# A change to a kernel

A Trainium2 kernel in raw Bass. Each change is traced through the code before it is run; then its result is given, and at the end why.

## The inputs

From the reference program:

~~~python
D_MODEL = 1024
BATCH = 1
SEQ = 256
DEPTH = 2
CHUNK = 64
HEAD_DIM = 64
SWA_HEADS = 8
SWA_KV_HEADS = 2
SWA_GROUP = SWA_HEADS // SWA_KV_HEADS
SWA_WINDOW = 128
SWA_WIN_CHUNKS = (SWA_WINDOW + CHUNK - 1) // CHUNK
RWKV_HEADS = 4
RWKV_W_RANK = 64
RWKV_A_RANK = 64
RWKV_G_RANK = 128
RWKV_GN_EPS = 64e-5
FOX_HEADS = 4
FOX_BLOCK = 128
DSA_HEADS = 4
IDX_HEADS = 4
IDX_DIM = 64
DSA_TOPK_MAX = 256
DSA_BLOCK = 128
D_FF = 2816
N_EXPERTS = 8
TOP_K = 2
D_FF_EXPERT = 1408
N_DENSE = (DEPTH + 1) // 2
N_MOE = DEPTH // 2
N_BRANCHES = 4
DN_ALPHA = (2 * DEPTH) ** 0.25
DN_BETA = (8 * DEPTH) ** -0.25
LN_EPS = 1e-5
ATTN_SCALE = HEAD_DIM ** -0.5
IDX_SCALE = IDX_DIM ** -0.5
IDX_W_SCALE = IDX_HEADS ** -0.5
SWA_Q = SWA_HEADS * HEAD_DIM
SWA_KV = SWA_KV_HEADS * HEAD_DIM
RWKV_W = RWKV_HEADS * HEAD_DIM
FOX_W = FOX_HEADS * HEAD_DIM
DSA_W = DSA_HEADS * HEAD_DIM
MIX_WIDTHS = (SWA_Q, RWKV_W, FOX_W, DSA_W)
MIX_WIDTH = SWA_Q + RWKV_W + FOX_W + DSA_W
D_IN = sum(IN_GROUPS)
def setup_inputs(seed=0):
    out = dict(first_inputs(seed))
    for name, value in second_inputs(seed + 1).items():
        if name != "x":
            out[name + "_2"] = value
    return out
def setup_inputs(seed=0):
    import zlib
    import numpy as np
    out = dict(_drawn_inputs(seed))
    spreads = {}
    factors = {'swa_sinks': 8.0,
     'rwkv_w_up': 8.0,
     'rwkv_a0': 7.995,
     'rwkv_k_k': 8.0,
     'rwkv_k_a': 3.975,
     'rwkv_gn_g': 4.98,
     'rwkv_gn_b': 7.933,
     'gate_bias': 3.769,
     'router_b': 4.769,
     'b_mod_2': 2.89,
     'norm_mix_2': 8.0,
     'moba_q_norm_2': 8.0,
     'moba_k_norm_2': 8.0,
     'moba_out_norm_2': 8.0,
     'diff_q_norm_2': 8.0,
     'diff_k_norm_2': 8.0,
     'diff_lambda_2': 4.545,
     'diff_subln_2': 8.0,
     'norm_ffn_2': 7.114}
    for name, (base, spread) in spreads.items():
        noise = np.random.default_rng([zlib.crc32(name.encode()), seed]).standard_normal(out[name].shape)
        drawn = base * np.exp(spread * noise) if base else spread * noise
        out[name] = __import__('jax').numpy.asarray(drawn.astype(out[name].dtype))
    for name, factor in factors.items():
        out[name] = (out[name] * factor).astype(out[name].dtype)
    return out
~~~

## The kernel

This version passes the check below. Parts that the changes do not touch are left out, as marked.

~~~python
from contextlib import ExitStack, contextmanager
import math
import numpy as np
import concourse.bass as bass
from concourse import mybir
F32 = mybir.dt.float32
U32 = mybir.dt.uint32
I32 = mybir.dt.int32
ALU = mybir.AluOpType
ACT = mybir.ActivationFunctionType
AX = mybir.AxisListType.X
P = 128
D = 1024
KT = D // P
SEQ = 256
NT = SEQ // P
DEPTH = 2
# ... lines 18 to 20 left out
FF = 1408
UNIT_FF = 256
FT = FF // P
# ... lines 24 to 29 stand in the diff
TWO_PI_B = float(np.floor((2 * math.pi - TWO_PI_A) * 2.0 ** 21) / 2.0 ** 21)
TWO_PI_C = 2 * math.pi - TWO_PI_A - TWO_PI_B
# ... lines 32 to 42 left out
SLOTS = 6
SLOT = 2048
UNIT = 256
MOD_HOME = {("ffn1", 0): 0, ("ffn2", 0): 1}
PACK = 3 * P
KEYS = [(0, P), (P, SEQ)]
MOD_UNITS = 6 * D // UNIT
# ... lines 50 to 52 left out
HEAD_GAINS = {"moba_q": "moba_q_norm_2", "moba_k": "moba_k_norm_2", "diff_q": "diff_q_norm_2",
# ... lines 54 to 57 left out
class Signals:
# ... lines 59 to 62 left out
        self.turn = None
    def sem(self, kind):
        if kind not in self.sems:
            self.sems[kind] = self.ctx.enter_context(self.nc.semaphore(kind))
        return self.sems[kind]
    def made(self, kind, *key, by=1):
        self.count[kind] = self.count.get(kind, 0) + by
        self.value[(kind, key)] = (self.count[kind], self.turn is not None)
        return self.sem(kind), by
    def also(self, kind, *key):
        self.value[(kind, key)] = (self.count[kind], self.turn is not None)
    def credit(self, kind):
        return self.known.per_turn[kind] if self.known and kind in CREDITED else 0
    def ready(self, kind, *key, back=0):
        value, looped = self.known.value[(kind, key)] if self.known else (1, False)
        if looped:
            step = self.known.per_turn[kind]
            return self.sem(kind), self.turn * step + (value + self.credit(kind) - back * step)
        return self.sem(kind), value
    @contextmanager
    def turns(self, eng, n, inner=None):
        before = dict(self.count)
        with eng.Fori(0, n) as turn:
            if inner is None:
                self.turn = turn
                yield turn
            else:
                with eng.Fori(0, inner) as place:
                    self.turn = turn * inner + place
                    yield place
        self.turn = None
        for kind, c in self.count.items():
            if c > before.get(kind, 0):
                self.per_turn[kind] = c - before.get(kind, 0)
def build(nc, a, out, known):
    with ExitStack() as ctx:
        S = Signals(nc, ctx, known)
        made, ready = S.made, S.ready
        def sb(name, shape, dt=F32):
            return ctx.enter_context(nc.sbuf_tensor(name, shape, dt))
        ring = sb("ring", [P, SLOTS, SLOT])
        x = sb("x", [P, NT, D])
        xT = sb("xT", [P, KT, SEQ])
        oT = sb("oT", [P, 10, SEQ])
# ... lines 107 to 111 left out
        router = sb("router", [P, KT, N_EXP])
# ... lines 113 to 115 left out
        ident = sb("ident", [P, P])
# ... lines 117 to 126 left out
        small = sb("small", [P, 256])
# ... lines 128 to 131 left out
        ARENA = 27700
        arena = sb("arena", [P, ARENA])
        psum = ctx.enter_context(nc.psum_tensor("psum", [P, 8, 512], F32))
        top = [0]
        def view(*shape, parts=P, at=None):
            n = int(np.prod(shape))
            o = top[0] if at is None else at
            if at is None:
                top[0] += n
            assert o + n <= ARENA, (o, n)
            v = arena[0:parts, o:o + n]
            names = "abcde"[:len(shape)]
            if len(shape) > 1:
                v = v.rearrange("p (%s) -> p %s" % (" ".join(names), " ".join(names)),
                                **{k: s for k, s in zip(names, shape)})
            return v
# ... lines 148 to 163 left out
        Wp, Wi, av, gv, sq, kp = [view(2, SEQ) for _ in range(6)]
# ... lines 165 to 175 left out
        top[0] = branch_end
# ... lines 177 to 183 left out
        top[0] = 0
        wb_last = view(5, D)
        prod = view(2, 2, 512)
        mergedT = view(KT, SEQ, at=10 * D)
# ... lines 188 to 202 stand in the diff
        logit = small[:, 32:48].rearrange("p (t e) -> p t e", t=NT)
        top8 = small[:, 48:64].rearrange("p (t e) -> p t e", t=NT)
# ... lines 205 to 211 stand in the diff
        m8 = small[:, 144:152]
        ss16, rt16, ri16 = [small[:, 152 + 16 * i:168 + 16 * i] for i in range(3)]
# ... lines 214 to 219 left out
        top[0] = 2560
# ... lines 221 to 235 left out
        top[0] = ARENA - 3 * SLOT - MOD_UNITS * UNIT
# ... lines 237 to 256 left out
        def kview(w):
            return w.rearrange("(k p) c -> p k c", p=P)
# ... lines 259 to 287 left out
        def dense_units(name, w1, w3, w2):
            for s in range(FFN_STEPS):
# ... lines 290 to 301 stand in the diff
        for l in range(DEPTH):
            segments += [("in2", l), ("out2", l), ("ffn2", l)]
# ... lines 304 to 307 left out
        def slot_of():
            n = [0]
            def take():
                n[0] += 1
                return (n[0] - 1) % SLOTS
            return take
        def barrier_of(eng):
            n = [0]
            def come():
                n[0] += 1
                eng.drain()
                eng.sem_inc(S.sem("phase_over"), 1)
                eng.wait_ge(S.sem("phase_over"), 4 * n[0])
            return come
        block = ctx.enter_context(nc.Block())
# ... lines 323 to 325 left out
        def _(sp):
            take = slot_of()
# ... lines 328 to 362 stand in the diff
                        load(unit, parts)
            for t in range(NT):
                sp.wait_ge(*ready("dve", "acc", "ffn2", DEPTH - 1, t))
                sp.dma_start(out[0, t * P:(t + 1) * P, :], x[:, t, :]).then_inc(S.sem("stored"), 16)
            sp.wait_ge(S.sem("stored"), 16 * NT)
        @block.gpsimd
        def _(pool):
            barrier = barrier_of(pool)
            def step(ins, *key):
                ins.then_inc(*made("pool", *key))
                pool.wait_ge(S.sem("pool"), S.count["pool"])
# ... lines 374 to 456 left out
            for kind in CREDITED:
                if known:
                    pool.sem_inc(S.sem(kind), known.per_turn[kind])
            for b in range(N_BARRIERS):
                barrier()
# ... lines 462 to 469 stand in the diff
                    turn_tables(0)
# ... lines 471 to 476 left out
        def _(act):
            barrier = barrier_of(act)
            def step(ins, *key):
                ins.then_inc(*made("act", *key))
            def two(v):
                return v.rearrange("p (a b) -> p a b", a=2)
            def dma(dst, src):
                act.dma_start(dst, src).then_inc(*made("param", by=16))
# ... lines 485 to 488 left out
            def keep_mod_rows(l):
                act.wait_ge(*ready("pe_job", "mod_rows", l, 0))
                step(act.copy(mod_rows[0:97, 0:4, :].rearrange("p c f -> p (c f)"),
                              psum[0:97, 2:4, :].rearrange("p b f -> p (b f)")), "mod_kept", l)
                act.wait_ge(*ready("pe_job", "mod_rows", l, 1))
                step(act.copy(mod_rows[0:97, 4:6, :].rearrange("p c f -> p (c f)"), psum[0:97, 1, :]), "mod_kept", l)
                act.wait_ge(*ready("act", "mod_kept", l))
                for g in range(4):
                    act.dma_start(mod_turned[12 * g:12 * g + 12, :], mod_rows[32 * g:32 * g + 1]
                                  .rearrange("o c (s f) -> o (c s) f", f=P)).then_inc(*made("mod_turned", l, by=16))
# ... lines 499 to 503 left out
            def dense(key):
                for s in range(FFN_STEPS):
                    act.wait_ge(*ready("pe_job", "h1", *key, s))
# ... lines 507 to 535 stand in the diff
                    gates_done[0] += 1
# ... lines 537 to 568 left out
            def turned(l, i):
# ... lines 570 to 605 left out
            for l in range(DEPTH):
# ... lines 607 to 700 left out
                if l == 0:
                    act.wait_ge(*ready("dve", "angles"))
# ... lines 703 to 709 stand in the diff
                    norm_root(1, "ln2", l)
# ... lines 711 to 713 left out
            def row_sum(which, l, t):
                act.wait_ge(*(ready("dve", "res", l, t) if which == "ffn" else ready("dve", "ln", "ln2", 1, t) if l == 0
# ... lines 716 to 792 left out
            for l in range(DEPTH):
# ... lines 794 to 879 left out
                warm_roots("ffn", l)
                row_sum("ffn", l, 0)
# ... lines 882 to 888 stand in the diff
            take = slot_of()
            def job(ins, *key):
                ins.then_inc(*made("pe_job", *key))
            def unit(*key):
                slot = take()
                pe.wait_ge(*ready("slot%d" % slot, "unit", *key))
# ... lines 895 to 897 left out
            def turn(src, tag, t, made_by=None):
# ... lines 899 to 958 left out
            def channel_tile(dst, w, c0, m, act_t=xT):
                for k in range(KT):
                    ins = pe.matmul(dst, w[:, k * 256 + c0:k * 256 + c0 + m], act_t[:, k, :],
                                    start=(k == 0), stop=(k == KT - 1))
                return ins
# ... lines 964 to 983 left out
            def first_step(key, hand_over):
                wt = [unit(key, w, 0) for w in ("w1", "w3")]
# ... lines 986 to 996 left out
            def dense(key, hand_over):
                first_step(key, hand_over)
                w2 = unit(key, "w2", 0)
                for s in range(1, FFN_STEPS):
                    for i, (w, what, eng) in enumerate((("w1", "silu", "act"), ("w3", "g", "dve"))):
# ... lines 1002 to 1004 left out
                        wt = unit(key, w, s)
# ... lines 1006 to 1009 left out
                    if s < FFN_STEPS - 1:
                        down(key, s - 1, w2)
                        w2 = unit(key, "w2", s)
# ... lines 1013 to 1017 left out
                down(key, last, w2_last, (0,))
                if key in MOD_HOME:
# ... lines 1020 to 1035 stand in the diff
                pe.matmul(psum[:, 5, 0:8], before[:], assigned[:, 0, :], start=True, stop=True)
                pe.matmul(psum[:, 5, 8:16], ones[:], assigned[:, 0, :], start=True, stop=False)
                pe.matmul(psum[:, 5, 8:16], before[:], assigned[:, 1, :], start=False, stop=True)
# ... lines 1039 to 1097 stand in the diff
                    for k2 in range(4):
# ... lines 1099 to 1588 left out
        def _(dve):
            barrier = barrier_of(dve)
            def step(ins, *key):
                ins.then_inc(*made("dve", *key))
                dve.wait_ge(S.sem("dve"), S.count["dve"])
            def xstep(ins, *key):
                ins.then_inc(*made("x_dve", *key))
                value = S.count["x_dve"] + S.credit("x_dve")
                dve.wait_ge(S.sem("x_dve"), S.turn * (known.per_turn["x_dve"] if known else 1) + value)
            def free(ins, *key):
                ins.then_inc(*made("dve", *key))
            def two(v):
                return v.rearrange("p (a b) -> p a b", a=2)
# ... lines 1602 to 1633 left out
            def dense(key):
# ... lines 1635 to 1645 left out
            def add_dense(seg, l, t):
                key = (seg, l)
                dve.wait_ge(*(ready("pe_job", "sum", *key) if t == 0 else ready("pe_job", "down", *key, FFN_STEPS - 1)))
                for h in range(2):
                    xh = x[:, t, h * 512:h * 512 + 512]
                    ys = psum[:, 4 + 2 * t + h, :]
                    if seg == "ffn1":
                        step(dve.scalar_tensor_tensor(out=xh, in0=xh, scalar=ALPHA, in1=ys, op0=ALU.mult,
                                                      op1=ALU.add), "acc", *key, t)
                    else:
# ... lines 1656 to 1673 stand in the diff
                                       .broadcast_to([P, NT, 2, N_EXP]),
                                       idxf[:, :, 0:2].unsqueeze(3).broadcast_to([P, NT, 2, N_EXP]), ALU.is_equal))
                step(dve.tensor_tensor(assigned[:], onehot[:, :, 0, :], onehot[:, :, 1, :], ALU.add), "assigned")
                dve.wait_ge(*ready("pe_job", "ranks"))
# ... lines 1678 to 1713 stand in the diff
                    step(dve.tensor_scalar(ang[:, 1, t * 8:t * 8 + 8], invf[:], ang[:, 0, t:t + 1], None, ALU.mult))
                for dst, quarter in ((1, 0.0), (2, 0.25)):
                    src = ang[:, 1, :] if dst == 1 else ang[:, 0, :]
                    if dst == 1:
                        step(dve.tensor_copy(ang[:, 0, :], ang[:, 1, :]))
                        src = ang[:, 0, :]
# ... lines 1720 to 1851 left out
            for l in range(DEPTH):
# ... lines 1853 to 1976 left out
                for qt, (k0, nk) in enumerate(KEYS):
# ... lines 1978 to 1989 left out
                    for rnd in range(TOPK // 8):
                        step(dve.max(m8, src))
                        step(dve.match_replace(picked[:, rnd % 2, 0:nk], m8, src, TAKEN))
                        src = picked[:, rnd % 2, 0:nk]
# ... lines 1994 to 2018 left out
                if l == 1:
                    for t in range(NT):
                        step(dve.tensor_scalar(acc[:, t, :], x[:, t, :], ALPHA, None, ALU.mult))
                    dve.wait_ge(*ready("pe_job", "router"))
# ... lines 2023 to 2030 left out
                    dve.wait_ge(*ready("act", "router_exp"))
# ... lines 2032 to 2038 stand in the diff
                    dve.wait_ge(*ready("rows", "ln2", 0))
# ... lines 2040 to 2169 left out
    _, known = program(arrays, None, bacc)
    nc, _ = program(arrays, known, bacc)
    r = run(nc, [arrays], core_ids=[0])
    return r.results[0]["out_0"]
~~~

## The check

Each version is built for the chip and then run in the instruction-level simulator with its race detector on. The run must end, and the outputs must be finite and agree with the reference within bounds. A version can fail by a data race, a semaphore race, a deadlock, NaN or inf, wrong values, a read of memory that it has not written, or a refusal by the build. The simulator fills memory that was never written with NaN and refuses most reads of bytes that still belong to an earlier tile.

## Change 1, to the kernel above

~~~diff
--- before.py
+++ after.py
@@ -24,6 +24,14 @@
 STEPS = (FT + 1) // 2
 FFN_STEPS = 2 * FF // UNIT_FF
 N_EXP = 8
+ROOM = 96
+GRP = 32
+SETS, SET = 2, 4
+GROUPS = SET * ROOM // GRP
+WIDE = SET * ROOM
+X_SLOTS, AHEAD = 11, 6
+BEFORE_MOE = DEPTH * (13 + 16 + 4) + 3 * FFN_STEPS
+BLOCKS = (FT + 1) // 2
 IN_SWA, IN_RWKV, IN_FOX, IN_DSA, IN_GATE = 0, 768, 1792, 2564, 3272
 TOPK = 64
 TWO_PI_A = 6.28125
@@ -188,15 +196,23 @@
         top[0] = 0
         sil = view(2, 512)
         gT = view(3, 512)
-        xgT, yb = view(KT, P), view(D)
-        gather, scatter, scatterT = view(NT, P), view(NT, P), view(NT, P)
-        acc = view(NT, D)
-        number, before = view(P), view(P)
-        number_i = view(P).bitcast(I32)
+        top[0] = 0
+        xgT, yb = view(KT, WIDE), view(2, 3, 512)
+        number, before = view(WIDE), view(P)
         onehot, ranked, assigned = view(NT, 2, N_EXP), view(NT, 2, N_EXP), view(NT, N_EXP)
-        rank, over, turn_of, slot1, found, found_slot, found_wt = [view(NT, 2) for _ in range(7)]
-        most, slot_now, wt_now, rounds = view(2), view(NT), view(NT), view(2)
-        rounds_i = view(2).bitcast(I32)
+        rank, over, code = [view(NT, 2) for _ in range(3)]
+        most, rounds, rounds_i = view(2), view(2), view(2).bitcast(I32)
+        xsil, other = view(3, 256), view(WIDE)
+        assert top[0] <= 8192
+        top[0] = 8192 + 672
+        hT, hx, acc, scatterT = view(FT, WIDE), view(2, 3, 256), view(NT, D), view(3, SEQ)
+        assert top[0] <= ARENA - 3 * SLOT - MOD_UNITS * UNIT + NT * D
+        top[0] = ARENA - 3 * SLOT - MOD_UNITS * UNIT + 2 * NT * D
+        x_slots = [view(SLOT) for _ in range(X_SLOTS - SLOTS - 2)]
+        gather, scatter = view(NT, WIDE), view(NT, WIDE)
+        number_i = scatter[:, 0, :].bitcast(I32)
+        x_slots = ([ring[:, (i + BEFORE_MOE) % SLOTS, :] for i in range(SLOTS)] + [oT[:, 0:8, :].rearrange("p a b -> p (a b)"),
+                                                            xT[:].rearrange("p a b -> p (a b)")] + x_slots)
         stat = small[:, 0:24].rearrange("p (t h s) -> p t h s", t=NT, h=2)
         mv = small[:, 24:28].rearrange("p (t s) -> p t s", t=NT)
         sd, rs = small[:, 28:30], small[:, 30:32]
@@ -205,7 +221,7 @@
         idx8 = small[:, 64:80].rearrange("p (t e) -> p t e", t=NT)
         idxf = small[:, 80:96].rearrange("p (t e) -> p t e", t=NT)
         wts = small[:, 96:100].rearrange("p (t e) -> p t e", t=NT)
-        e2, turn_no = small[:, 100:102], small[:, 102:103]
+        e2 = small[:, 100:102]
         comb, picks = small[:, 104:106], small[:, 106:110].rearrange("p (t e) -> p t e", t=NT)
         mx, nm, den, es, rc = [small[:, 208 + 8 * i:216 + 8 * i].rearrange("p (b q h) -> p b q h", b=2, q=NT)
                                for i in range(5)]
@@ -290,12 +306,29 @@
                 yield (name, "w1", s), [(0, UNIT_FF, kview(w1)[:, :, s * UNIT_FF:(s + 1) * UNIT_FF])]
                 yield (name, "w3", s), [(0, UNIT_FF, kview(w3)[:, :, s * UNIT_FF:(s + 1) * UNIT_FF])]
                 yield (name, "w2", s), [(None, D, kview(w2)[:, 2 * s:2 * s + 2, :])]
-        def ffn_units(name, w1, w3, w2):
-            for s in range(STEPS):
-                n = min(2, FT - 2 * s)
-                yield (name, "w1", s), [(0, n * P, kview(w1)[:, :, s * 256:s * 256 + n * P])]
-                yield (name, "w3", s), [(0, n * P, kview(w3)[:, :, s * 256:s * 256 + n * P])]
-                yield (name, "w2", s), [(None, D, kview(w2)[:, 2 * s:2 * s + n, :])]
+        def expert_units():
+            ks = [a[n][0].rearrange("e (k p) c -> p e k c", p=P) for n in ("exp_w1", "exp_w3")]
+            fs = a["exp_w2"][0].rearrange("e (f p) d -> p e f d", p=P)
+            for q in range(SETS):
+                es_ = slice(SET * q, SET * q + SET)
+                for c in range(BLOCKS - 1):
+                    for w, src in zip(("w1", "w3"), ks):
+                        for kp in range(KT // 2):
+                            yield (w, q, c, kp), [(2, 0, 256, src[:, es_, 2 * kp:2 * kp + 2, 256 * c:256 * c + 256])]
+                for kp in range(KT // 2):
+                    yield ("w13", q, kp), [(2, P * i, P, src[:, es_, 2 * kp:2 * kp + 2, FF - P:FF])
+                                           for i, src in enumerate(ks)]
+                for d in range(2):
+                    for j in range(FT):
+                        yield ("w2", q, d, j), [(1, 0, 512, fs[:, es_, j, 512 * d:512 * d + 512])]
+        x_units = list(expert_units())
+        x_place = {key: u for u, (key, _) in enumerate(x_units)}
+        assert len(x_units) % X_SLOTS == 0
+        def x_dmas(u):
+            return SET * len(x_units[u][1])
+        def x_landed(u, turn):
+            mine = range(u % X_SLOTS, len(x_units), X_SLOTS)
+            return turn * (16 * sum(x_dmas(v) for v in mine)) + 16 * sum(x_dmas(v) for v in mine if v <= u)
         segments = []
         for l in range(DEPTH):
             segments += [("in", l), ("gate", l), ("out", l), ("ffn1", l) if l == 0 else ("moe", l)]
@@ -328,35 +361,48 @@
             order = []
             for t in range(NT):
                 sp.dma_start(x[:, t, :], a["x"][0, t * P:(t + 1) * P, :]).then_inc(*made("x_in%d" % t, by=16))
-            def load(unit, parts, loop=""):
+            def load(unit, parts):
                 slot = take()
                 if len(order) >= SLOTS:
-                    old, old_back = order[-SLOTS]
-                    sp.wait_ge(*ready("x_pe" if loop else "pe_job", "unit", *old, back=old_back))
+                    sp.wait_ge(*ready("pe_job", "unit", *order[-SLOTS][0]))
                 for c0, n, src in parts:
                     k = src.shape[1]
                     if c0 is None:
                         dst = ring[:, slot, 0:k * D].rearrange("p (k c) -> p k c", k=k)
                     else:
                         dst = ring[:, slot, :].rearrange("p (k c) -> p k c", k=KT)[:, :, c0:c0 + n]
-                    inc = made(loop + "slot%d" % slot, "unit", *unit, by=16)
-                    sp.dma_start(dst, src).then_inc(*inc)
+                    sp.dma_start(dst, src).then_inc(*made("slot%d" % slot, "unit", *unit, by=16))
                 order.append((unit, 0))
             for seg, l in segments:
                 if seg in ("ffn1", "ffn2"):
                     for unit, parts in dense_units((seg, l), *dense_weights(seg, l)):
                         load(unit, parts)
                 elif seg == "moe":
-                    sp.wait_ge(*ready("pe_job", "unit", *order[-1][0]))
+                    def load_expert_unit(u):
+                        slot = x_slots[u % X_SLOTS]
+                        for n, c0, w, src in x_units[u][1]:
+                            dst = slot.rearrange("p (e k c) -> p e k c", e=SET, k=n)
+                            for x_ in range(SET):
+                                sp.dma_start(dst[:, x_, :, c0:c0 + w] if n > 1 else dst[:, x_, 0, c0:c0 + w],
+                                             src[:, x_]).then_inc(S.sem("x_slot%d" % (u % X_SLOTS)), 16)
+                    assert len(order) == BEFORE_MOE
+                    for u in range(AHEAD):
+                        sp.wait_ge(*ready("pe_job", "unit", *order[u - SLOTS][0]))
+                        load_expert_unit(u)
                     sp.wait_ge(*ready("dve", "rounds"))
-                    n_rounds = sp.value_load(rounds_i[0:1, 0:1], min_val=1, max_val=2)
-                    with S.turns(sp, n_rounds, N_EXP) as e:
-                        here = list(ffn_units(("moe", l), a["exp_w1"][0, e], a["exp_w3"][0, e], a["exp_w2"][0, e]))
-                        del order[:]
-                        order.extend([(unit, 1) for unit, _ in here[-SLOTS:]])
-                        for unit, parts in here:
-                            load(unit, parts, "x_")
+                    sp.wait_ge(*ready("pe_job", "router"))
+                    n_rounds = sp.value_load(rounds_i[0:1, 0:1], min_val=1, max_val=3)
+                    n = len(x_units)
+                    with S.turns(sp, n_rounds):
+                        for u in range(AHEAD, n + AHEAD):
+                            if u >= X_SLOTS:
+                                sp.wait_ge(*ready("x_pe", "unit", *x_units[u - X_SLOTS][0]))
+                            else:
+                                sp.wait_ge(*ready("x_pe", "unit", *x_units[u - X_SLOTS + n][0], back=1))
+                            load_expert_unit(u % n)
                     sp.wait_ge(*ready("pe_job", "spread", 0, 0))
+                    for u in range(AHEAD):
+                        sp.wait_ge(S.sem("x_slot%d" % u), x_landed(u, n_rounds))
                     del order[:]
                 else:
                     for unit, parts in unit_list((seg, l)):
@@ -462,8 +508,8 @@
                 if b == BARRIERS_1 - 1:
                     fetch_modulation(0)
                 if b == 2 * BARRIERS_1 - 1:
-                    step(pool.iota(number_i[:], [[1, P]], base=0, channel_multiplier=0))
-                    step(pool.tensor_copy(number[:], number_i[:]))
+                    step(pool.iota(number_i, [[1, WIDE]], base=0, channel_multiplier=0))
+                    step(pool.tensor_copy(number[:], number_i))
                     step(pool.memset(before[:], 1.0))
                     pool.affine_select(out=before[:], in_=before[:], compare_op=ALU.is_ge, fill=0.0, base=-1,
                                        pattern=[[1, P]], channel_multiplier=-1).then_inc(*made("pool", "numbers"))
@@ -507,29 +553,60 @@
                     if s >= 2:
                         act.wait_ge(*ready("dve", "g", *key, s - 2))
                     step(act.activation(sil[:, s % 2, :], psum[:, (2 * s) % 4, :], ACT.Silu), "silu", *key, s)
-            def ffn(seg, l):
-                if seg == "moe":
-                    act.wait_ge(*ready("pe_job", "gather0"))
-                    step(act.copy(xgT[:].rearrange("p (b k) c -> p b (k c)", b=2), psum[:, 6:8, :]), "xg0")
-                    act.wait_ge(*ready("dve", "rounds"))
-                    n_turns = act.value_load(rounds_i[0:1, 1:2], min_val=N_EXP, max_val=2 * N_EXP)
-                    with S.turns(act, n_turns):
-                        for s in range(STEPS):
-                            n = P * min(2, FT - 2 * s)
-                            act.wait_ge(*ready("x_pe", "h1", s))
-                            act.wait_ge(*ready("x_dve", "g", (s - 2) % STEPS, back=0 if s >= 2 else 1))
-                            act.activation(sil[:, s % 2, 0:n], psum[:, (2 * s) % 4, 0:n], ACT.Silu)\
-                                .then_inc(*made("x_act", "silu", s))
-                        act.wait_ge(*ready("x_pe", "down", STEPS - 1))
-                        act.copy(yb[:].rearrange("p (b c) -> p b c", b=2), psum[:, 4:6, :])\
-                            .then_inc(*made("x_act", "yb"))
-                        act.wait_ge(*ready("x_pe", "gather"))
-                        act.copy(xgT[:].rearrange("p (b k) c -> p b (k c)", b=2), psum[:, 6:8, :])\
-                            .then_inc(*made("x_act", "xg"))
-                else:
-                    dense((seg, l))
-                    if (seg, l) in MOD_HOME:
-                        keep_mod_rows(MOD_HOME[(seg, l)])
+            def experts():
+                act.wait_ge(*ready("dve", "rounds"))
+                n_rounds = act.value_load(rounds_i[0:1, 0:1], min_val=1, max_val=3)
+                def xstep(ins, *key):
+                    ins.then_inc(*made("x_act", *key))
+                def keep_tokens(q):
+                    for k in range(0, KT, 2):
+                        act.wait_ge(*ready("x_pe", "gather", q, k))
+                        xstep(act.copy(xgT[:, k, :], psum[:, 6, 0:WIDE]), "xg", q, k)
+                def gate_block(q, c):
+                    n = 256 if c < BLOCKS - 1 else P
+                    act.wait_ge(*ready("x_pe", "h1", q, c))
+                    if c > 0 or q > 0:
+                        act.wait_ge(*ready("x_dve", "g", *((q, c - 1) if c > 0 else (q - 1, BLOCKS - 1))))
+                    else:
+                        act.wait_ge(*ready("x_dve", "g", SETS - 1, BLOCKS - 1, back=1))
+                    xstep(act.activation(xsil[:, :, 0:n], psum[:, 3 * (c % 2):3 * (c % 2) + 3, 0:n], ACT.Silu),
+                          "silu", q, c)
+                def keep_block(q, c):
+                    n = min(2, FT - 2 * c)
+                    act.wait_ge(*ready("x_pe", "turned", q, c))
+                    xstep(act.copy(hT[:, 2 * c:2 * c + n, :], psum[:, 6:6 + n, 0:WIDE]), "hT", q, c)
+                def keep_scatter(q):
+                    act.wait_ge(*ready("x_pe", "scatterT", q))
+                    xstep(act.copy(scatterT[:, 0:2, :], psum[:, 6, :].rearrange("p (a b) -> p a b", a=2)),
+                          "scatterT", q)
+                    xstep(act.copy(scatterT[:, 2, :], psum[:, 7, 0:SEQ]), "scatterT", q)
+                def keep_rows_of(q, d):
+                    act.wait_ge(*ready("x_pe", "y", q, d))
+                    xstep(act.copy(yb[:, d], psum[:, 3 * d:3 * d + 3, :]), "y", q, d)
+                with S.turns(act, n_rounds):
+                    keep_tokens(0)
+                    for q in range(SETS):
+                        gate_block(q, 0)
+                        gate_block(q, 1)
+                        keep_block(q, 0)
+                        gate_block(q, 2)
+                        keep_block(q, 1)
+                        gate_block(q, 3)
+                        keep_block(q, 2)
+                        keep_scatter(q)
+                        gate_block(q, 4)
+                        keep_block(q, 3)
+                        keep_block(q, 4)
+                        gate_block(q, 5)
+                        keep_block(q, 5)
+                        if q + 1 < SETS:
+                            keep_tokens(q + 1)
+                        keep_rows_of(q, 0)
+                        keep_rows_of(q, 1)
+            def feed_forward(seg, l):
+                dense((seg, l))
+                if (seg, l) in MOD_HOME:
+                    keep_mod_rows(MOD_HOME[(seg, l)])
             def gates(l, n, banks):
                 for _ in range(n):
                     j = gates_done[0] % 16
@@ -703,7 +780,10 @@
                     for side, sign in ((0, -1.0), (1, 1.0)):
                         step(act.activation(trig_sin[:, :, side, :], two(ang[:, 1, :]), ACT.Sin, scale=sign))
                     step(act.activation(trig_cos[:], two(ang[:, 2, :]), ACT.Sin), "trig")
-                ffn("ffn1" if l == 0 else "moe", l)
+                if l == 0:
+                    feed_forward("ffn1", 0)
+                else:
+                    experts()
                 if l == 0:
                     warm_roots("ln2", l)
                     norm_root(0, "ln2", l)
@@ -882,7 +962,7 @@
                 modulate("ffn", l, 0)
                 row_sum("ffn", l, 1)
                 modulate("ffn", l, 1)
-                ffn("ffn2", l)
+                feed_forward("ffn2", l)
         @block.tensor
         def _(pe):
             barrier = barrier_of(pe)
@@ -1020,16 +1100,6 @@
                     add_mod(MOD_HOME[key], 1)
                 down(key, last - 1, w2, (1,))
                 down(key, last, w2_last, (1,))
-            def gather_tokens():
-                for k in range(KT):
-                    for t in range(NT):
-                        ins = pe.matmul(psum[:, 6 + k // 4, (k % 4) * P:(k % 4) * P + P], x[:, t, k * P:k * P + P],
-                                        gather[:, t, :], start=(t == 0), stop=(t == NT - 1))
-                return ins
-            def turn_scatter():
-                for t in range(NT):
-                    ins = pe.transpose(psum[:, 4, t * P:t * P + P], scatter[:, t, :], ident[:])
-                return ins
             def experts():
                 pe.wait_ge(*ready("pool", "numbers"))
                 pe.wait_ge(*ready("dve", "assigned"))
@@ -1039,59 +1109,137 @@
                 pe.matmul(psum[:, 5, 16:24], ones[:], assigned[:, 0, :], start=True, stop=False)
                 job(pe.matmul(psum[:, 5, 16:24], ones[:], assigned[:, 1, :], start=False, stop=True), "ranks")
                 pe.wait_ge(*ready("dve", "rounds"))
-                pe.wait_ge(*ready("dve", "matrices0"))
-                job(gather_tokens(), "gather0")
-                job(turn_scatter(), "turned0")
-                pe.wait_ge(*ready("act", "xg0"))
-                pe.wait_ge(*ready("dve", "scatterT0"))
-                n_turns = pe.value_load(rounds_i[0:1, 1:2], min_val=N_EXP, max_val=2 * N_EXP)
+                n_rounds = pe.value_load(rounds_i[0:1, 0:1], min_val=1, max_val=3)
                 def xjob(ins, *key):
                     ins.then_inc(*made("x_pe", *key))
                 def xunit(*key):
-                    slot = take()
-                    pe.wait_ge(*ready("x_slot%d" % slot, "unit", *key))
-                    return ring[:, slot, :]
-                def down(s, w2):
-                    n = min(2, FT - 2 * s)
-                    pe.wait_ge(*ready("x_dve", "g", s))
+                    u = x_place[key]
+                    pe.wait_ge(S.sem("x_slot%d" % (u % X_SLOTS)), x_landed(u, S.turn))
+                    return x_slots[u % X_SLOTS]
+                held = {}
+                def free_bank(b, *key):
+                    kind, old, back = held.get(b, ("x_dve", ("acc", SETS - 1, 1, b - 6), 1))
+                    pe.wait_ge(*ready(kind, *old, back=back))
+                    held[b] = key[0], key[1:], 0
+                def gather_tokens(q, k):
+                    if k == 0:
+                        pe.wait_ge(*ready("x_dve", "gather", q))
+                    free_bank(6 + k % 2, ("x_act", "x_dve")[k % 2], "xg", q, k)
+                    for t in range(NT):
+                        ins = pe.matmul(psum[:, 6 + k % 2, 0:WIDE], x[:, t, k * P:k * P + P], gather[:, t, :],
+                                        start=(t == 0), stop=(t == NT - 1))
+                    xjob(ins, "gather", q, k)
+                def spread_unit(key, k0, o, n):
+                    slot = xunit(*key)
+                    for k2 in range(2):
+                        k = k0 + k2
+                        for g in range(GROUPS):
+                            w0 = (2 * (g * GRP // ROOM) + k2) * 256
+                            ins = pe.matmul(psum[GRP * (g % 4):GRP * (g % 4) + GRP, o[0] + g // 4, o[1]:o[1] + n],
+                                            xgT[:, k, GRP * g:GRP * g + GRP], slot[:, w0:w0 + n],
+                                            start=(k == 0), stop=(k == KT - 1))
+                    return ins
+                def block(q, c, w):
+                    for kp in range(KT // 2):
+                        if w == "w1" and kp == 0 and c >= 2:
+                            pe.wait_ge(*ready("x_dve", "g", q, c - 2))
+                        ins = spread_unit((w, q, c, kp), 2 * kp, (3 * (c % 2), 256 * (w == "w3")), 256)
+                        xjob(ins, "unit", w, q, c, kp)
+                    S.also("x_pe", "h1" if w == "w1" else "h3", q, c)
+                def last_block(q):
+                    c = BLOCKS - 1
+                    for kp in range(KT // 2):
+                        if kp == 0:
+                            pe.wait_ge(*ready("x_dve", "g", q, c - 2))
+                        ins = spread_unit(("w13", q, kp), 2 * kp, (3 * (c % 2), 0), 256)
+                        xjob(ins, "unit", "w13", q, kp)
+                        if kp == 1:
+                            turn_block(q, c - 1)
+                    S.also("x_pe", "h1", q, c)
+                    S.also("x_pe", "h3", q, c)
+                def turn_block(q, c):
+                    n = min(2, FT - 2 * c)
+                    pe.wait_ge(*ready("x_dve", "g", q, c))
                     for f in range(n):
-                        for h in range(2):
-                            ins = pe.matmul(psum[:, 4 + h, :], gT[:, s % 3, f * P:f * P + P],
-                                            w2[:, f * D + h * 512:f * D + h * 512 + 512],
-                                            start=(s == 0 and f == 0), stop=(s == STEPS - 1 and f == n - 1))
-                    xjob(ins, "down", s)
-                    S.also("x_pe", "unit", ("moe", 1), "w2", s)
-                with S.turns(pe, n_turns):
-                    pe.wait_ge(*ready("x_act", "xg", back=1))
-                    w2 = None
-                    for s in range(STEPS):
-                        n = min(2, FT - 2 * s)
-                        for i, (w, what, eng) in enumerate((("w1", "silu", "x_act"), ("w3", "g", "x_dve"))):
-                            b = (2 * s + i) % 4
-                            if s < 2:
-                                pe.wait_ge(*ready("x_dve", "acc", s, back=1))
-                            else:
-                                pe.wait_ge(*ready(eng, what, s - 2))
-                            wt = xunit(("moe", 1), w, s)
-                            for f in range(n):
-                                ins = channel_tile(psum[:, b, f * P:f * P + P], wt, f * P, P, xgT)
-                            xjob(ins, "h1" if i == 0 else "h3", s)
-                            S.also("x_pe", "unit", ("moe", 1), w, s)
-                        if s == 1:
-                            pe.wait_ge(*ready("x_act", "yb", back=1))
-                        if s >= 1:
-                            down(s - 1, w2)
-                        w2 = xunit(("moe", 1), "w2", s)
-                    down(STEPS - 1, w2)
-                    pe.wait_ge(*ready("x_dve", "matrices"))
-                    xjob(gather_tokens(), "gather")
-                    pe.wait_ge(*ready("x_act", "yb"))
-                    for t in range(NT):
-                        for h in range(2):
-                            ins = pe.matmul(psum[:, 2 * t + h, :], scatterT[:, t, :], yb[:, h * 512:h * 512 + 512],
-                                            start=True, stop=True)
-                        xjob(ins, "scattered", t)
-                    xjob(turn_scatter(), "turned")
+                        free_bank(6 + f, "x_act", "hT", q, c)
+                        for r in range(3):
+                            ins = pe.transpose(psum[:, 6 + f, r * P:r * P + P], hx[:, c % 2, r, f * P:f * P + P],
+                                               ident[:])
+                    xjob(ins, "turned", q, c)
+                def turn_scatter(q):
+                    pe.wait_ge(*ready("x_dve", "scatter", q))
+                    for r in range(3):
+                        if r != 1:
+                            free_bank(6 + r // 2, "x_act", "scatterT", q)
+                        for t in range(NT):
+                            o = (r % 2) * 256 + t * P
+                            ins = pe.transpose(psum[:, 6 + r // 2, o:o + P], scatter[:, t, r * P:r * P + P], ident[:])
+                    xjob(ins, "scatterT", q)
+                def down_unit(q, d, j):
+                    if j == 0 and d == 0:
+                        pe.wait_ge(*ready("x_dve", "g", q, BLOCKS - 2))
+                    elif j == 0:
+                        pe.wait_ge(*ready("x_dve", "g", q, BLOCKS - 1))
+                    if j % 2 == 0 and d == 0:
+                        pe.wait_ge(*ready("x_act", "hT", q, j // 2))
+                    slot = xunit("w2", q, d, j)
+                    for g in range(GROUPS):
+                        w0 = (g * GRP // ROOM) * 512
+                        ins = pe.matmul(psum[GRP * (g % 4):GRP * (g % 4) + GRP, 3 * d + g // 4, :],
+                                        hT[:, j, GRP * g:GRP * g + GRP], slot[:, w0:w0 + 512],
+                                        start=(j == 0), stop=(j == FT - 1))
+                    xjob(ins, "unit", "w2", q, d, j)
+                    if j == FT - 1:
+                        S.also("x_pe", "y", q, d)
+                def scatter_rows(q, d, t):
+                    if t == 0:
+                        pe.wait_ge(*ready("x_act", "y", q, d))
+                        pe.wait_ge(*ready("x_act", "scatterT", q))
+                    free_bank(6 + t, "x_dve", "acc", q, d, t)
+                    for r in range(3):
+                        ins = pe.matmul(psum[:, 6 + t, :], scatterT[:, r, t * P:t * P + P], yb[:, d, r, :],
+                                        start=(r == 0), stop=(r == 2))
+                    xjob(ins, "scattered", q, d, t)
+                with S.turns(pe, n_rounds):
+                    for k in range(KT):
+                        gather_tokens(0, k)
+                    pe.wait_ge(*ready("x_act", "xg", 0, KT - 2))
+                    pe.wait_ge(*ready("x_dve", "xg", 0, KT - 1))
+                    for q in range(SETS):
+                        block(q, 0, "w1")
+                        if q > 0:
+                            scatter_rows(q - 1, 1, 0)
+                            scatter_rows(q - 1, 1, 1)
+                        block(q, 0, "w3")
+                        block(q, 1, "w1")
+                        turn_block(q, 0)
+                        block(q, 1, "w3")
+                        block(q, 2, "w1")
+                        turn_block(q, 1)
+                        block(q, 2, "w3")
+                        block(q, 3, "w1")
+                        turn_block(q, 2)
+                        block(q, 3, "w3")
+                        turn_scatter(q)
+                        block(q, 4, "w1")
+                        turn_block(q, 3)
+                        block(q, 4, "w3")
+                        last_block(q)
+                        for j in range(FT):
+                            down_unit(q, 0, j)
+                            if j == 2:
+                                turn_block(q, BLOCKS - 1)
+                            elif j > 2 and q + 1 < SETS:
+                                gather_tokens(q + 1, j - 3)
+                        for j in range(FT):
+                            down_unit(q, 1, j)
+                            if j in (2, 4):
+                                scatter_rows(q, 0, j // 2 - 1)
+                        if q + 1 < SETS:
+                            pe.wait_ge(*ready("x_act", "xg", q + 1, KT - 2))
+                            pe.wait_ge(*ready("x_dve", "xg", q + 1, KT - 1))
+                    scatter_rows(SETS - 1, 1, 0)
+                    scatter_rows(SETS - 1, 1, 1)
             def out_rows(kind, l, src):
                 ws = []
                 for t in range(NT):
@@ -1656,18 +1804,6 @@
                         gs = xs[:, t, h * 512:h * 512 + 512]
                         step(dve.tensor_tensor(gs, ys, grow[:, 1, h * 512:h * 512 + 512], ALU.mult))
                         step(dve.tensor_tensor(xh, gs, xh, ALU.add), "acc", *key, t)
-            def matrices(do):
-                do(dve.tensor_scalar(found[:], turn_of[:], turn_no, None, ALU.is_equal))
-                do(dve.tensor_tensor(found_slot[:], found[:], slot1[:], ALU.mult))
-                do(dve.tensor_reduce(slot_now[:], found_slot[:], AX, ALU.add))
-                do(dve.tensor_tensor(found_wt[:], found[:], wts, ALU.mult))
-                do(dve.tensor_reduce(wt_now[:], found_wt[:], AX, ALU.add))
-                do(dve.tensor_scalar(slot_now[:], slot_now[:], -1.0, None, ALU.add))
-                do(dve.tensor_scalar(turn_no, turn_no, 1.0, None, ALU.add))
-                for t in range(NT):
-                    do(dve.tensor_scalar(gather[:, t, :], number[:], slot_now[:, t:t + 1], None, ALU.is_equal))
-                    do(dve.tensor_scalar(scatter[:, t, :], number[:], slot_now[:, t:t + 1], wt_now[:, t:t + 1],
-                                         ALU.is_equal, ALU.mult), "matrices" if do is xstep else "matrices0")
             def experts():
                 dve.wait_ge(*ready("pool", "numbers"))
                 step(dve.tensor_tensor(onehot[:], number[:, 0:N_EXP].unsqueeze(1).unsqueeze(1)
@@ -1678,36 +1814,76 @@
                 for c in range(2):
                     step(dve.tensor_tensor(ranked[:, :, c, :], onehot[:, :, c, :],
                                            psum[:, 5, 0:16].rearrange("p (t e) -> p t e", t=NT), ALU.mult))
+                step(dve.tensor_reduce(most[:, 0:1], psum[:, 5, 16:24], AX, ALU.max))
+                step(dve.tensor_scalar(rounds[:, 0:1], most[:, 0:1], float(ROOM), 1.0, ALU.is_gt, ALU.add))
+                step(dve.tensor_scalar(rounds[:, 1:2], most[:, 0:1], float(2 * ROOM), None, ALU.is_gt))
+                step(dve.tensor_tensor(rounds[:, 0:1], rounds[:, 0:1], rounds[:, 1:2], ALU.add))
+                step(dve.tensor_copy(rounds_i[:], rounds[:]), "rounds")
                 step(dve.tensor_reduce(rank[:], ranked[:], AX, ALU.add))
-                step(dve.tensor_scalar(over[:], rank[:], float(P), None, ALU.is_ge))
-                step(dve.scalar_tensor_tensor(out=turn_of[:], in0=over[:], scalar=float(N_EXP), in1=idxf[:, :, 0:2],
+                step(dve.tensor_scalar(over[:], rank[:], float(ROOM), None, ALU.is_ge))
+                step(dve.tensor_scalar(code[:], rank[:], float(2 * ROOM), None, ALU.is_ge))
+                step(dve.tensor_tensor(over[:], over[:], code[:], ALU.add))
+                step(dve.scalar_tensor_tensor(out=code[:], in0=over[:], scalar=float((N_EXP - 1) * ROOM), in1=rank[:],
                                               op0=ALU.mult, op1=ALU.add))
-                step(dve.scalar_tensor_tensor(out=slot1[:], in0=over[:], scalar=-float(P), in1=rank[:],
+                step(dve.scalar_tensor_tensor(out=code[:], in0=idxf[:, :, 0:2], scalar=float(ROOM), in1=code[:],
                                               op0=ALU.mult, op1=ALU.add))
-                step(dve.tensor_scalar(slot1[:], slot1[:], 1.0, None, ALU.add))
-                step(dve.tensor_reduce(most[:, 0:1], psum[:, 5, 16:24], AX, ALU.max))
-                step(dve.tensor_scalar(rounds[:, 0:1], most[:, 0:1], float(P), 1.0, ALU.is_gt, ALU.add))
-                step(dve.tensor_scalar(rounds[:, 1:2], rounds[:, 0:1], float(N_EXP), None, ALU.mult))
-                step(dve.tensor_copy(rounds_i[:], rounds[:]), "rounds")
-                matrices(step)
-                dve.wait_ge(*ready("pe_job", "turned0"))
-                step(dve.tensor_copy(scatterT[:], two(psum[:, 4, 0:SEQ])), "scatterT0")
-                n_turns = dve.value_load(rounds_i[0:1, 1:2], min_val=N_EXP, max_val=2 * N_EXP)
-                with S.turns(dve, n_turns):
-                    matrices(xstep)
-                    for s in range(STEPS):
-                        n = P * min(2, FT - 2 * s)
-                        dve.wait_ge(*ready("x_act", "silu", s))
-                        dve.wait_ge(*ready("x_pe", "h3", s))
-                        dve.tensor_tensor(gT[:, s % 3, 0:n], sil[:, s % 2, 0:n], psum[:, (2 * s + 1) % 4, 0:n],
-                                          ALU.mult).then_inc(*made("x_dve", "g", s))
+                n_rounds = dve.value_load(rounds_i[0:1, 0:1], min_val=1, max_val=3)
+                def pick_tokens(q):
+                    if q > 0:
+                        dve.wait_ge(*ready("x_pe", "gather", q - 1, KT - 1))
                     for t in range(NT):
-                        dve.wait_ge(*ready("x_pe", "scattered", t))
-                        for h in range(2):
-                            part_of = acc[:, t, h * 512:h * 512 + 512]
-                            xstep(dve.tensor_tensor(part_of, part_of, psum[:, 2 * t + h, :], ALU.add), "acc", t)
-                    dve.wait_ge(*ready("x_pe", "turned"))
-                    xstep(dve.tensor_copy(scatterT[:], two(psum[:, 4, 0:SEQ])), "scatterT")
+                        xstep(dve.tensor_scalar(gather[:, t, :], number[:], code[:, t, 0:1], None, ALU.is_equal))
+                        xstep(dve.tensor_scalar(other[:], number[:], code[:, t, 1:2], None, ALU.is_equal))
+                        xstep(dve.tensor_tensor(gather[:, t, :], gather[:, t, :], other[:], ALU.add), "gather", q)
+                def weigh_tokens(q):
+                    if q > 0:
+                        dve.wait_ge(*ready("x_pe", "scatterT", q - 1))
+                    for t in range(NT):
+                        xstep(dve.tensor_scalar(scatter[:, t, :], number[:], code[:, t, 0:1], wts[:, t, 0:1],
+                                                ALU.is_equal, ALU.mult))
+                        xstep(dve.tensor_scalar(other[:], number[:], code[:, t, 1:2], wts[:, t, 1:2],
+                                                ALU.is_equal, ALU.mult))
+                        xstep(dve.tensor_tensor(scatter[:, t, :], scatter[:, t, :], other[:], ALU.add), "scatter", q)
+                    xstep(dve.tensor_scalar(code[:], code[:], -float(WIDE), None, ALU.add))
+                def keep_tokens(q):
+                    for k in range(1, KT, 2):
+                        dve.wait_ge(*ready("x_pe", "gather", q, k))
+                        dve.tensor_copy(xgT[:, k, :], psum[:, 7, 0:WIDE]).then_inc(*made("x_dve", "xg", q, k))
+                def gate_block(q, c):
+                    n, o = (256, 256) if c < BLOCKS - 1 else (P, P)
+                    dve.wait_ge(*ready("x_act", "silu", q, c))
+                    dve.wait_ge(*ready("x_pe", "h3", q, c))
+                    if c >= 2:
+                        dve.wait_ge(*ready("x_pe", "turned", q, c - 2))
+                    dve.tensor_tensor(hx[:, c % 2, :, 0:n], xsil[:, :, 0:n],
+                                      psum[:, 3 * (c % 2):3 * (c % 2) + 3, o:o + n], ALU.mult)\
+                        .then_inc(*made("x_dve", "g", q, c))
+                def add_rows(q, d):
+                    for t in range(NT):
+                        dve.wait_ge(*ready("x_pe", "scattered", q, d, t))
+                        part_of = acc[:, t, d * 512:d * 512 + 512]
+                        dve.tensor_tensor(part_of, part_of, psum[:, 6 + t, :], ALU.add)\
+                            .then_inc(*made("x_dve", "acc", q, d, t))
+                with S.turns(dve, n_rounds):
+                    pick_tokens(0)
+                    keep_tokens(0)
+                    weigh_tokens(0)
+                    for q in range(SETS):
+                        if q > 0:
+                            add_rows(q - 1, 1)
+                        gate_block(q, 0)
+                        gate_block(q, 1)
+                        if q + 1 < SETS:
+                            pick_tokens(q + 1)
+                        gate_block(q, 2)
+                        gate_block(q, 3)
+                        gate_block(q, 4)
+                        gate_block(q, 5)
+                        if q + 1 < SETS:
+                            weigh_tokens(q + 1)
+                            keep_tokens(q + 1)
+                        add_rows(q, 0)
+                    add_rows(SETS - 1, 1)
             def angles():
                 step(dve.tensor_copy(ang[:, 0, 0:NT], pos[:]))
                 for t in range(NT):
@@ -2032,7 +2208,6 @@
                     step(dve.tensor_scalar(wts[:, :, 0], e2, 1.0, None, ALU.add))
                     step(dve.reciprocal(wts[:, :, 0], wts[:, :, 0]))
                     step(dve.tensor_tensor(wts[:, :, 1], wts[:, :, 0], e2, ALU.mult))
-                    step(dve.memset(turn_no, 0.0))
                 if l == 0:
                     angles()
                     dense(("ffn1", 0))
~~~

### Trace

1. The diff in order.
   - Constants: `ROOM`=96, `WIDE`=384, `GROUPS`=12, `X_SLOTS`=11, `AHEAD`=6, `BEFORE_MOE`=2*33+33=99.
   - Arena views: `xgT`, `yb`, `number`, `code`, `xsil`, `hT`, `hx`, `acc`, `scatterT`, `gather`, `scatter`; `x_slots` over `ring`, `oT`, `xT` and arena.
   - `turn_no` goes.
   - `expert_units`, `x_landed`: units and `x_slot0..10` totals.
   - SP: six units ahead, then a loop of 1 to 3 rounds.
   - Pool: `number_i` aliases `scatter`, 384 wide.
   - ACT: `experts()` on banks 0-7.
   - PE: `experts()` with 32-row groups, banks 0-5 for the units' products and 6-7 for gathers, turns and scatters.
   - DVE: `rounds`, `code`, pick, weigh, gate and add; the `acc` add becomes a bare increment.
   - The `turn_no` memset goes.

2. Space. Low part: 3072+3072+384+128+80+12+6+768+384 = 7906, within 8192. From 8864: 4224+1536+2048+768 ends at 17440; the limit is 15412+2048=17460. From 19508: 3*2048+768+768 ends at 27188, within 27700. What else lives in 8192-8864 and above 15412 is left out.

3. Unit counts. Per set 5*2*4+4+22=66, so 132 units, 12 per slot. Ring start for u=0 is (0+99)%6=3, and `order[-6]` is unit 93, slot 3. The ahead load waits for the right reader. At u=6..10, `x_units[u - 11 + 132]` with `back=1` passes on credit in turn 0; those slots are `oT`, `xT` and arena, and SP has waited for "rounds" and "router". At u=11 it waits for unit 0; at u=137 for unit 126, same turn. The keys `("w1", q, c, kp)`, `("w13", q, kp)`, `("w2", q, d, j)` match the `xjob` keys and order.

4. Can an x_slot wait be met by other increments? A plain unit posts 4*16=64, a w13 unit 8*16=128. `x_landed` asks for the whole total through u, and u+11 is issued only after PE's "unit" increment for u. The Trainium skill's DMA page warns about two in-flight DMAs sharing a semaphore; here the full sum is awaited, so no partial fill passes. The six leftover units are awaited with `x_landed(u, n_rounds)` before `del order[:]`. Closed.

5. Codes. Rank 100, expert 2: over=1, code=672+100+192=964=768+196, so round 1, set 0, column 196, expert 196//96=2, row 4. Each turn subtracts 2*384=768. `pick_tokens(1)` follows one subtraction, `weigh_tokens(1)` uses the same code. For 256 tokens, >96 and >192 give 3 rounds. Closed. The `scatter` column's weight and both-hit sums are right, since a token's experts differ.

6. Layout. `w0 = (2*(g*32//96)+k2)*256` gives g=3: expert 1, 512, matching `p (e k c)`. w2: `w0 = e*512`. Outputs start at partitions 0, 32, 64, 96, and rows 32g agree with `hx`, `hT`, `scatterT` thirds. w13 puts w1 in 0:128 and w3 in 128:256; ACT reads `0:n` with n=128 and DVE `o:o+n` = 128:256. Closed.

7. Deadlock. PE order: w1(0), w3(0), w1(1), turn0, w3(1), w1(2), turn1. ACT: gate0, gate1, keep0, gate2, keep1. gate1 needs w1(1), issued before turn0; turn1 needs hT(0), copied before gate2. PE w1(2) needs g(0), which needs silu(0) and h3(0). Middle: `turn_scatter` takes banks 6 and 7 after hT(2); turn3 waits for scatterT, which ACT does before gate4. Turn 4 falls inside `last_block` after kp=1, and keep4 precedes gate5. Gather k=0..7 runs at j=3..10; ACT drains bank 6, DVE bank 7, and both do so before y and acc. No cycle. The first `free_bank` waits back one turn, met by credit.

8. Reuse of SBUF. `hx[:, c%2]` waits for "turned", c-2; for c=0 of the next set DVE has passed "scattered", later on PE than the turns. `xsil` waits for the preceding g. `yb`, `scatterT`, `hT` and `xgT` are rewritten only after later PE jobs than their readers. Closed.

9. Banks 0-5 while w3 is computed. PE: `ins = spread_unit((w, q, c, kp), 2 * kp, (3 * (c % 2), 256 * (w == "w3")), 256)`. For c=0, w1 fills banks 0-2 columns 0:256 and w3 the same banks, columns 256:512. Of PE's work, ACT's `gate_block` waits only for "h1" (its other wait is for the preceding g) and then reads `psum[:, 3*(c%2):3*(c%2)+3, 0:n]`. Does PE hold w3 until silu is done? The only wait in `block` is for w == "w1" and c >= 2, on g(c-2). `block(q, 0, "w3")` waits only for its weight slots. So the read of banks 0-2 and PE's writes into them are unordered, in all four quadrants. The bytes differ, and w3's start clears only bits of finished w1 sums. Yet the Trainium skill's PSUM page says that TensorE writes and ScalarE reads on one bank and quadrant at once raise a collision, disjoint columns included. The old code kept w1 in `(2*s)%4` and w3 in `(2*s+1)%4`. This fault recurs for c=1..4; for c=5 both halves finish together. Not closed.

10. Other bank pairs. DVE reads w3 columns only after silu, and w1(c+2) waits for g(c). y(q,0) in banks 0-2 is copied while PE works in 3-5; the next w1(0) follows `scatter_rows(q, 0, ...)`, which waited for y. Banks 6-7 are closed by `free_bank`.

11. Same-engine order on DVE. The old add was `xstep(... "acc", t)`, which waits for its own increment. The new one is `.then_inc(*made("x_dve", "acc", q, d, t))` without a wait. Within the loop, acc(0,1,t) to acc(1,1,t) is ordered through `free_bank` on PE. The final adds, acc(1,1,0) and acc(1,1,1), have no later `free_bank` in the last round. `experts()` ends there with no wait on x_dve. The Vector page says a same-engine read after write is not made safe by the pipeline drain. A following read of `acc` would be exposed, unless the left-out lines put a barrier or wait first. Open, possible only.

12. Weighing. Numbers, slots, codes and lifetimes close. The leading fault is step 9: an ACT read and PE writes share banks 0-2 with no semaphore, met at the first block of the first round; step 11 is a second, later exposure whose reader is left out. Both have the form of an unordered access. The forecast is a race or PSUM bank conflict, with doubt about whether disjoint columns of one bank are reported by the check.

Verdict before the run: it fails with a data race (chance of passing: 46 in 100).

### Result

The version failed with a data race.

~~~text
PsumBankConflict: PSUM bank conflict (core 0): Activation READ(psum) and the earlier PE WRITE(psum) both use PSUM bank 0, partitions 0-31, and nothing orders them: the earlier instruction is PE instruction #3193 and engine Activation is only synchronized with PE instructions through #3180.
Prior Instruction I-6958 :  PE Matmult out=[dt.float32@psum_set+256:[[4096, 32], [1, 256]]] in=[dt.float32@ring_set+2304:[[12288, 128], [1, 256]], dt.float32@arena_set+384:[[27700, 128], [1, 32]]] start_tensor_calc=False stop_tensor_calc=False tile_size=(128, 32) tile_position=(0, 0) 
Current Instruction I-2515 : ACT Activation wait:S[x_dve]>=R[Activation_tmp_2512] out=[dt.float32@arena_set+6754:[[27700, 128], [1, 768]]] in=[dt.float32@psum_set:[[4096, 128], [512, 3], [1, 256]], 0, 1, 0] func=ActivationFunctionType.Silu  update:S[x_act]++1
~~~

## Trying a fix

Step 9 found it: Matmult #3193 writes psum+256, the w3 columns, in bank 0, partitions 0-31, while Silu reads columns 0:256, synchronized only through #3180. PE must wait for silu before each w3 block. Step 11's final acc adds also lack a completion wait.

~~~diff
--- before.py
+++ after.py
@@ -1142,4 +1142,6 @@
                 def block(q, c, w):
                     for kp in range(KT // 2):
+                        if w == "w3" and kp == 0:
+                            pe.wait_ge(*ready("x_act", "silu", q, c))
                         if w == "w1" and kp == 0 and c >= 2:
                             pe.wait_ge(*ready("x_dve", "g", q, c - 2))
@@ -1885,4 +1887,5 @@
                         add_rows(q, 0)
                     add_rows(SETS - 1, 1)
+                    dve.wait_ge(*ready("x_dve", "acc", SETS - 1, 1, NT - 1))
             def angles():
                 step(dve.tensor_copy(ang[:, 0, 0:NT], pos[:]))
~~~

The new wait covers c=0..4 in both sets. ACT's silu needs only h1 of this block and g of the previous one, both issued earlier on PE, so no cycle appears. Later hT increments follow silu on the same engine. The DVE wait stands inside the turn, so its count is defined, and no semaphore total changes. Left-out users of the arena, xT or oT may still hide a second fault. Chance of passing: 66 in 100.

The patched version passed the check.

The run confirms that the two waits together clear the reported conflict and close no cycle; it was in the simulator, not on a chip. The patch cures the fault, giving up the overlap of silu with w3 of its own block. "PE must wait" is too strong: ACT's `gate_block` could wait for "h3" instead. "both issued earlier on PE" is false for g, which DVE posts. "needs only" leaves out that ACT must first get through the copies before each `gate_block` in its own order; the PE jobs that those copies wait for are issued before the new wait too. The `acc` hunk, tested by no run alone and waiting every round, is unproven.

## Why change 1 failed

The rule is in the message and on the Trainium skill's PSUM page. Engines collide per bank and quadrant, disjoint columns included, and colliding reads mostly return wrong data. The old kernel kept w1 and w3 in different banks, `(2 * s) % 4` and `(2*s+1)%4`. A chip would be harmed wherever the accesses overlap (not run).

The trace in hindsight. The forecast before the first run was right, and step 9 decided it. The result settles step 12's doubt "whether disjoint columns of one bank are reported": they are. The recurrence for c=1..4 follows from the code, but no run showed it alone. Step 11's exposure was never reported: its reader is left out, the failing run stopped earlier, and the patched version adds a wait for the last "acc" increment. Whether the version needed that wait stays open. Step 2 rested on left-out lines for the neighbours of the new arena views; the patched version passed with those views unchanged.

To carry over. When a change packs two matmul products into different columns of one PSUM bank, check that another engine's read of the first product is ordered against every PE write to that bank in the quadrants it reads, not only against those to its own columns.
